# A change to a kernel

A Trainium2 kernel in raw Bass. Each change is traced through the code before it is run; then its result is given, and at the end why.

## The inputs

From the reference program:

~~~python
D_MODEL = 1024
BATCH = 1
SEQ = 1024
DEPTH = 1
DEC_BATCH = 8
DEC_SEQ = 1
PAST_LEN = 2048
PAGE_SIZE = 128
HEADS_A = 16
KV_HEADS_A = 4
GROUP_A = HEADS_A // KV_HEADS_A
HEAD_DIM_A = D_MODEL // HEADS_A
WINDOW = 128
HEADS_B = 4
DK_B = D_MODEL // 2 // HEADS_B
DV_B = D_MODEL // HEADS_B
GATE_RANK = 16
GATE_TEMP = 16.0
GLA_CHUNK = 64
PEER_HEADS = 8
N_KEYS = 128
N_EXPERTS = N_KEYS * N_KEYS
PEER_TOPK = 16
PEER_DKEY = 256
PEER_DHALF = PEER_DKEY // 2
PEER_BLOCK = 256
EPS = 1e-6
COLS = (HEADS_A * HEAD_DIM_A, KV_HEADS_A * HEAD_DIM_A, KV_HEADS_A * HEAD_DIM_A,
        HEADS_B * DK_B, HEADS_B * DK_B, HEADS_B * DV_B, HEADS_B * DV_B,
        GATE_RANK, D_MODEL, D_MODEL)
IN_COLS = sum(COLS)
kernel_name = "hybrid_swa_gla_peer_step"
_drawn_inputs = setup_inputs
def setup_inputs(seed: int = 0) -> dict:
    key = jax.random.key(seed)
    ks = jax.random.split(key, 20)
    f32 = jnp.float32
    nrm = lambda k, shape, scale: jax.random.normal(k, shape, f32) * scale
    return {
        "x_prompt": nrm(ks[0], (BATCH, SEQ, D_MODEL), 1.0),
        "x_sample": nrm(ks[1], (DEC_BATCH, DEC_SEQ, D_MODEL), 1.0),
        "cache_k_win": nrm(ks[2], (DEPTH, DEC_BATCH, WINDOW, KV_HEADS_A, HEAD_DIM_A), 1.0),
        "cache_v_win": nrm(ks[3], (DEPTH, DEC_BATCH, WINDOW, KV_HEADS_A, HEAD_DIM_A), 1.0),
        "state_gla": nrm(ks[4], (DEPTH, DEC_BATCH, HEADS_B, DK_B, DV_B), 1.0),
        "norm1_g": 1.0 + nrm(ks[5], (DEPTH, D_MODEL), 0.05),
        "w_in": nrm(ks[6], (DEPTH, D_MODEL, IN_COLS), D_MODEL ** -0.5),
        "w_gla_gate": nrm(ks[7], (DEPTH, GATE_RANK, HEADS_B * DK_B), GATE_RANK ** -0.5),
        "b_gla_gate": nrm(ks[8], (DEPTH, HEADS_B * DK_B), 0.1),
        "attn_sinks": nrm(ks[9], (DEPTH, HEADS_A), 0.5),
        "gla_norm_g": 1.0 + nrm(ks[10], (DEPTH, DV_B), 0.05),
        "w_out": nrm(ks[11], (DEPTH, D_MODEL, D_MODEL), D_MODEL ** -0.5),
        "norm2_g": 1.0 + nrm(ks[12], (DEPTH, D_MODEL), 0.05),
        "peer_wq": nrm(ks[13], (DEPTH, D_MODEL, PEER_HEADS * PEER_DKEY), D_MODEL ** -0.5),
        "peer_subkeys": nrm(ks[14], (DEPTH, PEER_HEADS, 2, N_KEYS, PEER_DHALF), PEER_DHALF ** -0.5),
        "peer_u": nrm(ks[15], (DEPTH, N_EXPERTS, D_MODEL), D_MODEL ** -0.5),
        "peer_v": nrm(ks[16], (DEPTH, N_EXPERTS, D_MODEL), 0.5),
        "final_norm_g": 1.0 + nrm(ks[17], (D_MODEL,), 0.05),
    }
def setup_inputs(seed=0):
    import zlib
    import numpy as np
    out = dict(_drawn_inputs(seed))
    spreads = {}
    factors = {}
    for name, (base, spread) in spreads.items():
        noise = np.random.default_rng([zlib.crc32(name.encode()), seed]).standard_normal(out[name].shape)
        drawn = base * np.exp(spread * noise) if base else spread * noise
        out[name] = __import__('jax').numpy.asarray(drawn.astype(out[name].dtype))
    for name, factor in factors.items():
        out[name] = (out[name] * factor).astype(out[name].dtype)
    return out
~~~

## The kernel

This version passes the check below. Parts that the changes do not touch are left out, as marked.

~~~python
import numpy as np
import concourse.bass as bass
from concourse import mybir
from contextlib import ExitStack
P = 128
D = 1024
KC = D // P
SEQ = 1024
NS = 8
TILES = SEQ // P
CH = (2, 2, 2, 2)
NCH = len(CH)
TM = max(CH)
# ... lines 14 to 18 left out
HB, DK, DV = 4, 128, 256
# ... lines 20 to 78 left out
SEG_GSIZE = [2 if i >= WHOLE else GROUP for i in range(len(SEGS))]
# ... lines 80 to 122 left out
        self.sem, self.keys, self.n = sem, {k: i + 1 for i, k in enumerate(keys)}, 0
    def at(self, key):
        return self.keys[key]
# ... lines 126 to 131 left out
def pair_jobs(c):
    return [(t, min(2, CH[c] - t), P) for t in range(0, CH[c], 2)] + ([(ST, 1, NS)] if c == SC else [])
def gla_units(c):
    return [(h, t, n) for h in range(HB) for t, n, R in pair_jobs(c) if R == P]
def ga_after(c, n):
    h, t, k = gla_units(c)[n]
    return h if t + k == CH[c] else None
def mixer_order(c):
    NQ = 4 * CH[c]
    at, A, B = [("at", n) for n in range(NQ + 2)], [("factors", n) for n in range(len(gla_units(c)))], [("gla", n) for n in range(len(gla_units(c)))]
    if c == SC:
        at = [at[0]] + [x for n in range(1, NQ + 2) for x in (at[n], ("sat", n - 1))]
# ... lines 144 to 150 stand in the diff
    s = c == SC
    tokens = lambda w: w + 6 * s
    out = [(("norm", i), 12) for i in range(2)]
# ... lines 154 to 160 stand in the diff
    out += [(("q", q), 12) for q in range(HC + 1)] + ([(("sr", g), 18) for g in range(4)] if s else [])
    out += [(("rt", i), 9) for i in range(12)]
    return out
def marks(c):
    if c == 0:
        return {k: 0 for k, _ in stages(c)}
    lo = 0 if c == 1 else SEG_STEP[SEG_OF[FIRST[c - 1]]] - MARGIN
# ... lines 168 to 176 left out
def windows():
    out = [[(0, SAMPLE_IN[i], None), (SAMPLE_OUT, QUADS, "S")] for i in range(2)]
    for i in range(2):
        taken = [(LOAD_AT[n], SEGS[j] != "S" and j < WHOLE - 2 and OUT_AT[j] + 1, j) for n, (j, k) in enumerate(LOADS) if n % 2 == i]
        out.append(sorted(between(taken) + copied(i)))
    for i in range(2):
        out.append(between([(ACC_AT[j], STORE_AT[j] + 1, j) for j in range(i, WHOLE, 2)]))
    return out
def copied(i):
    out = []
    for j in range(i, WHOLE, 2):
        if SEGS[j] != "S":
            loads = [LOAD_AT[n] for n, (k, _) in enumerate(LOADS) if n % 2 == i and k > j]
            out.append((SEG_STEP[j] + (AHEAD if j else LAG), min([SEG_DONE[j]] + loads) - AHEAD, ("n2", j)))
    return out
def between(taken):
    out = [(0, taken[0][0] - AHEAD, None)] if taken[0][0] > AHEAD else []
    for (_, end, j), (begin, _, _) in zip(taken, taken[1:]):
        if end and end + AHEAD < begin - AHEAD:
            out.append((end + AHEAD, begin - AHEAD, j))
    return out
WINDOWS = windows()
def ring_places():
    places, count, last_use = {}, [0] * (RING + EXTRA), [(-1, r) for r in range(RING + EXTRA)]
    opens, closes, order = {}, {}, []
    for q in range(QW + DRAIN):
        rows = [("u", 2 * q + j) for j in range(2)] if q < QW else []
        rows += [("v", 2 * at + j) for at in SUMS[q] if at < QW for j in range(2)]
        for x in rows:
            here = [r for r in range(RING)] + [RING + e for e in range(EXTRA) if any(lo <= q < hi for lo, hi, _ in WINDOWS[e])]
            r = min(here, key=lambda r: last_use[r])
            if r >= RING:
                lo, hi, why = next(w for w in WINDOWS[r - RING] if w[0] <= q < w[1])
# ... lines 210 to 215 left out
            order.append(r)
# ... lines 217 to 222 left out
BY_PE = {"norm": 2.0, "fm": 0.8, "va": 0.8, "at": 1.0, "gate": 2.0, "gla": 1.45, "sgla": 1.3, "rb": 0.0, "gb": 0.0, "mg": 0.0,
         "wo": 0.0, "n2": 0.5, "q": 1.2, "sr": 2.0, "rt": 2.0}
def rows_by_pe():
    rate = [1.0] * QUADS
    for c in range(1, NCH):
        last = None
# ... lines 229 to 237 left out
    for r in rate:
        debt += r
        rows.append(max(0, min(2, int(debt + 0.5))))
# ... lines 241 to 244 left out
    return SEGS[ITEMS[x][0]] == "S" or x % 2 < PE_ROWS[SUM_STEP[x // 2]]
PE_ENDS = [(lambda xs: (xs[0], xs[-1]))([x for x, (j, _) in enumerate(ITEMS) if j == i and by_pe(x)]) for i in range(len(SEGS))]
DVE_ROWS = [[x for x, (j, _) in enumerate(ITEMS) if j == i and not by_pe(x)] for i in range(len(SEGS))]
def unit_point(c, i):
    kind, u = UNITS[i]
    if c == SC and (kind, u) == ("rb", 0):
        return ("sgla", 0)
# ... lines 252 to 258 stand in the diff
    for c in range(NCH):
        NQ = 4 * CH[c]
        tm = lambda kind, u, eng: [((kind, c, u, p[0]), eng) for p in pair_jobs(c)]
        for t, _ in tiles_of(c):
            jobs += [(("nT", c, t, g), "dve") for g in range(2)]
        for b in range(FMB):
            jobs.append((("fm", c, b), "act"))
        jobs += tm("va", 0, "act")
        for what, n in mixer_order(c):
            if what == "at":
                if n < NQ:
                    jobs += [(("S", c, n, g), "dve") for g in range(2)]
                    if n % CH[c] == 0:
                        jobs += tm("vb", n // CH[c], "act")
                if n >= 2:
                    jobs.append((("O", c, n - 2), "dve"))
                if 1 <= n <= NQ:
                    jobs += [(("PT", c, n - 1, g), "act") for g in range(2)]
            if what == "sat":
                jobs += [(k, "sat") for k in {0: [("sS",)], 4: [("sPT",)], 6: [("sO",)], 8: [("sOt", 0), ("sOt", 1)]}.get(n, [])]
            if what == "between":
                if c == SC + 1:
                    jobs += [(("eT",), "dve"), (("gT",), "dve")]
                if c == NCH - 1:
                    jobs.append((("kwin",), "dve"))
            if (what, n) == ("gate", 0):
                jobs += [(("gate", c, h), "dve") for h in range(HB)]
                if c == SC:
# ... lines 287 to 299 stand in the diff
            jobs.append((("kSt",), "dve"))
            for b in range(NS + 1):
                if b < NS:
                    jobs += [(("vB", b, g), "dve") for g in range(2)]
                if b:
                    jobs += [(("ogS", b - 1, g), "dve") for g in range(2)]
        for kind in ("rb", "gb"):
            for u in range(4):
                jobs += tm(kind, u, "act")
        for t, _ in tiles_of(c):
            jobs += [(("uT", c, t, g), "act") for g in range(2)]
        for u in range(4):
            jobs += tm("wo", u, "dve")
        for t, _ in tiles_of(c):
            jobs += [(("n2T", c, t, g), "act") for g in range(2)]
        for q in range(HC + 1):
            jobs += [(("q", c, q), "act")] if q < HC else []
            jobs += [(("s", c, q - 1), "dve")] if q >= 1 else []
        if c == SC:
            jobs += [(("sR", g), "dve") for g in range(4)]
    return jobs
BANKS = 4
FIRST_BANKS = 6
def bank_turns(jobs):
    first = next(i for i, (key, _) in enumerate(jobs) if key == ("nT", 1, 0, 0))
    bank_of, before, last = {}, {}, {}
    for i, (key, _) in enumerate(jobs):
        b = i % FIRST_BANKS if i < first else (i - first) % BANKS
        bank_of[key], before[key], last[b] = b, last.get(b), key
    return bank_of, before, [last[b] for b in range(BANKS, FIRST_BANKS)]
def build(nc, a, o):
# ... lines 331 to 334 left out
    with ctx:
# ... lines 336 to 353 left out
        state = sb("state", [P, HB, DV])
        glag = sb("glag", [P, DV])
        scT = sb("scT", [P, 2, P])
        kdTok = sb("kdTok", [P, 2, P])
# ... lines 358 to 407 left out
        vog = vgb[:, :].rearrange("p (t d) -> p t d", t=TM + 1)
# ... lines 409 to 458 left out
        jobs = psum_jobs()
        full = Signal(sem("full"), [k for k, _ in jobs])
        evac = {e: Signal(sem(f"evac_{e}"), [k for k, who in jobs if who == e]) for e in ("act", "dve", "sat")}
        owner = dict(jobs)
        bank_of, bank_before, bank_last = bank_turns(jobs)
        def B(key):
            return bank[bank_of[key]]
        def room(pe, key):
            before = bank_before[key]
            if before is not None:
                pe.wait_ge(evac[owner[before]].sem, evac[owner[before]].at(before))
            return B(key)
        def emptied(eng, key):
            eng.wait_ge(evac[owner[key]].sem, evac[owner[key]].at(key))
        def filled(eng, key):
            eng.wait_ge(full.sem, full.at(key))
# ... lines 475 to 510 left out
        sc_ready = Signal(sem("sc_ready"), [(c, n, j) for c, n in gk for j in range(gla_units(c)[n][2])])
# ... lines 512 to 582 left out
        def pool_quad(pool, q):
# ... lines 584 to 586 left out
            for kind, x in rows:
# ... lines 588 to 613 left out
                if (kind, x) in OPENS:
# ... lines 615 to 617 left out
                    elif why == "S":
                        pool.wait_ge(d_hs, stored(SC))
                        pool.wait_ge(d_ns, stored(SC))
                        pool.wait_ge(full.sem, full.at(("n2T", SC, ST, 1)))
# ... lines 622 to 675 left out
        def sp_program(sp):
# ... lines 677 to 692 left out
            for c in CC:
                NG = len(gla_units(c))
                for i, (kind, u) in enumerate(UNITS):
# ... lines 696 to 698 left out
                    if n >= WR:
                        last = unit_end(c, i - WR) if i >= WR else unit_end(c - 1, NU + i - WR)
                        sp.wait_ge(full.sem, full.at(last))
# ... lines 702 to 716 left out
                    if c == SC and (kind, u) == ("vb", 3):
                        emptied(sp, ("va", c, 0, ST))
                        sp.wait_ge(full.sem, full.at(("sS",)))
# ... lines 720 to 723 left out
                    if (kind, u) == ("rb", 1) and c == SC:
                        emptied(sp, ("st", c, NG - 1, gla_units(c)[-1][2] - 1))
                        sp.wait_ge(full.sem, full.at(("st", c, NG - 1, gla_units(c)[-1][2] - 1)))
                        for b in range(NS):
                            if b >= S0:
                                quads(MARKS[c][("sgla", b - S0 + 1)])
                                sp.wait_ge(full.sem, full.at(("ogS", b - S0, 1)))
# ... lines 731 to 747 left out
                    if (kind, u) == ("wo", 0):
# ... lines 749 to 752 left out
                        if c == SC:
                            sp.dma_start(vog[0:NS, ST, :], a["xs"]).then_inc(d_r[c], 16)
                        sp.dma_start(g2b, a["g2"].partition_broadcast(P)).then_inc(d_g2, 16)
                    if (kind, u) == ("wq", 1) and c < NCH - 1:
# ... lines 757 to 759 left out
                        sp.dma_start(o["h"][rows, :].rearrange("(t p) d -> p t d", p=P), vog[:, 0:CH[c], :]).then_inc(d_hs, 16)
                        if c == SC:
                            sp.dma_start(o["h"][SEQ:SEQ + NS, :], vog[0:NS, ST, :]).then_inc(d_hs, 16)
# ... lines 763 to 767 left out
                    if (kind, u) == ("wq", 2) and c + 1 < NCH:
                        sp.wait_ge(d_ns, stored(c))
                        sp.wait_ge(full.sem, full.at(("n2T", c, tiles_of(c)[-1][0], 1)))
# ... lines 771 to 778 left out
        def pe_quad(pe, q):
            mm = nc.tensor.matmul
# ... lines 781 to 802 left out
        def pe_sample_attention(pe, i):
            mm, tr = nc.tensor.matmul, nc.tensor.transpose
            if i == 0:
# ... lines 806 to 812 left out
                last.then_inc(full.sem, full.did(("sS",)))
            if i == 4:
                pe.wait_ge(smx.sem, smx.at("p"))
                tr(room(pe, ("sPT",))[:, 0:P], Ps, ident).then_inc(full.sem, full.did(("sPT",)))
            if i == 6:
# ... lines 818 to 824 left out
                last.then_inc(full.sem, full.did(("sO",)))
            if i == 8:
                emptied(pe, ("sO",))
                for g in range(2):
# ... lines 829 to 831 left out
                    last.then_inc(full.sem, full.did(("sOt", g)))
        def pe_sample_gla(pe, beside):
            mm, tr = nc.tensor.matmul, nc.tensor.transpose
# ... lines 835 to 837 left out
            last.then_inc(full.sem, full.did(("kSt",)))
            emptied(pe, ("vb", SC, 3, ST))
            pe.wait_ge(fmz, 1)
            for b in range(NS + 1):
                beside("sgla", b)
                if b < NS:
                    for g in range(2):
                        ps = room(pe, ("vB", b, g))
                        mm(ps[:, :], ident[0:NS, b:b + 1].broadcast_to((NS, P)), vog[0:NS, ST, g * 512:(g + 1) * 512], start=True, stop=True)\
                            .then_inc(full.sem, full.did(("vB", b, g)))
                if b:
                    pe.wait_ge(s0n.sem, s0n.at(b - 1))
                    for g in range(2):
# ... lines 851 to 854 left out
                        last.then_inc(full.sem, full.did(("ogS", b - 1, g)))
        def pe_program(pe):
            mm, tr = nc.tensor.matmul, nc.tensor.transpose
# ... lines 858 to 866 left out
            def token_major(c, kind, u, p):
# ... lines 868 to 875 left out
                last.then_inc(full.sem, full.did(key))
            def unit(c, kind, u):
                weights(c, kind, u)
                for p in pair_jobs(c):
                    token_major(c, kind, u, p)
            def turn(key, t, R, g):
# ... lines 882 to 885 left out
                last.then_inc(full.sem, full.did(key))
            pe.wait_ge(d_cst, 32)
            for c in CC:
                CT, NQ = CH[c] * P, 4 * CH[c]
                wide = CT + (NS if c == SC else 0)
                _, _, E, Qd, E0, _ = recurrence_room(c)
                def beside(*point):
                    if c:
                        quads(MARKS[c][point])
# ... lines 895 to 901 left out
                for b in range(FMB):
# ... lines 903 to 912 left out
                    last.then_inc(full.sem, full.did(("fm", c, b)))
# ... lines 914 to 916 left out
                def attention(n):
                    beside("at", n, 0)
                    if n < NQ:
# ... lines 920 to 922 left out
                        for g in range(2):
                            ps = room(pe, ("S", c, n, g))
                            for i in range(2):
                                last = mm(ps[:, i * 256:(i + 1) * 256], qaT[lo:lo + 64, 4 * Q + 2 * g + i, t * P:(t + 1) * P],
                                          kaT[lo:lo + 64, Q, t * P:(t + 2) * P], start=True, stop=True)
                            last.then_inc(full.sem, full.did(("S", c, n, g)))
                        if n % CH[c] == 0:
                            unit(c, "vb", n // CH[c])
                    if n >= 2:
                        m = n - 2
                        t, q = m // 4, m % 4
                        if m == 0:
                            emptied(pe, ("va", c, 0, pair_jobs(c)[-1][0]))
                        emptied(pe, ("PT", c, m, 1))
                        ps = room(pe, ("O", c, m))
                        for i in range(4):
                            for kb in range(2):
                                j = (2 * (i % 2) + kb) * P
                                last = mm(ps[:, i * HD:(i + 1) * HD], PT[:, m % 2, i // 2, j:j + P], va[:, t + kb, q * HD:(q + 1) * HD],
                                          start=(kb == 0), stop=(kb == 1))
                        last.then_inc(full.sem, full.did(("O", c, m)))
                    beside("at", n, 1)
                    if 1 <= n <= NQ:
                        m = n - 1
                        pe.wait_ge(p_ready.sem, p_ready.at((c, m)))
                        for g in range(2):
# ... lines 949 to 953 left out
                            last.then_inc(full.sem, full.did(("PT", c, m, g)))
                def between():
                    if c == SC + 1:
                        pe.wait_ge(routed.sem, routed.at(SC))
                        tr(room(pe, ("eT",))[:, 0:NS], eidS, ident[0:NS, 0:NS]).then_inc(full.sem, full.did(("eT",)))
                        tr(room(pe, ("gT",))[:, 0:NS], gateS, ident[0:NS, 0:NS]).then_inc(full.sem, full.did(("gT",)))
                    if c == NCH - 1:
# ... lines 961 to 963 left out
                        last.then_inc(full.sem, full.did(("kwin",)))
                def gate_scores():
                    beside("gate", 0)
                    pe.wait_ge(d_par, 96)
                    emptied(pe, ("fm", c, 18))
                    for h in range(HB):
                        ps = room(pe, ("gate", c, h))
                        mm(ps[:, 0:CT], wg[:, h * DK:(h + 1) * DK], zbT[:, 0:CT], start=True, stop=True)\
                            .then_inc(full.sem, full.did(("gate", c, h)))
                    if c == SC:
                        ps = room(pe, ("gateS",))
# ... lines 975 to 985 stand in the diff
                        tok = slice((t0 + j) * P, (t0 + j + 1) * P)
                        for g in range(2):
                            ps = room(pe, ("L", c, n, j, g))
                            for i in range(4):
                                l = 4 * g + i
                                kk, qq = (E[:, l, col], Qd[:, 1 + l, col]) if l < LV else (kbT[:, h, tok], qbT[:, h, tok])
                                last = mm(ps[:, i * P:(i + 1) * P], kk, qq, start=True, stop=True)
                            last.then_inc(full.sem, full.did(("L", c, n, j, g)))
                    ps = room(pe, ("kdT", c, n))
                    for j in range(nt):
                        last = tr(ps[:, j * P:(j + 1) * P], E[:, 7, j * P:(j + 1) * P], ident)
# ... lines 997 to 1018 stand in the diff
                    if what == "sat":
                        pe_sample_attention(pe, n)
                    if what == "between":
                        between()
                    if (what, n) == ("gate", 0):
                        gate_scores()
                    if what == "gla":
                        recurrence(n)
                    if what == "ga":
                        unit(c, "ga", n)
                if c == SC:
                    pe_sample_gla(pe, beside)
                for kind in ("rb", "gb"):
                    for u in range(4):
                        beside(kind, u)
                        unit(c, kind, u)
# ... lines 1035 to 1039 left out
                for t, R in tiles_of(c):
                    emptied(pe, ("uT", c, t, 1))
                for u in range(4):
                    beside("wo", u)
                    unit(c, "wo", u)
# ... lines 1045 to 1050 left out
                for t, R in tiles_of(c):
                    emptied(pe, ("n2T", c, t, 1))
                pe.wait_ge(d_keys, 16 * (c + 1))
                for q in range(HC + 1):
                    beside("q", q)
                    if q < HC:
# ... lines 1057 to 1059 left out
                        for k in range(KC):
                            last = mm(ps[:, 0:wide], w[:, k, (q % 2) * P:(q % 2 + 1) * P], nT[:, k, 0:wide], start=(k == 0), stop=(k == KC - 1))
                        last.then_inc(full.sem, full.did(("q", c, q)))
                    if q >= 1:
                        m = q - 1
                        emptied(pe, ("q", c, m))
                        ps = room(pe, ("s", c, m))
                        for t in range(CH[c]):
                            last = mm(ps[:, t * P:(t + 1) * P], qh[:, m % 2, t * P:(t + 1) * P], keysT[:, m, :], start=True, stop=True)
                        last.then_inc(full.sem, full.did(("s", c, m)))
                if c == SC:
                    for g in range(4):
                        ps = room(pe, ("sR", g))
                        for i in range(4):
                            last = mm(ps[0:NS, i * P:(i + 1) * P], qSs[:, 4 * g + i, :], keysT[:, 4 * g + i, :], start=True, stop=True)
                        last.then_inc(full.sem, full.did(("sR", g)))
# ... lines 1076 to 1078 left out
        def act_quad(act, q):
            A = nc.scalar.activation
            for i, s in enumerate(SEGS):
                if SEG_STEP[i] == q and s != "S":
# ... lines 1083 to 1094 left out
                    A(n2p[:, :], n2, ACT.Copy).then_inc(n2_in.sem, n2_in.did(i))
            for m, (at, x) in GROUP_STEP.items():
                if at + 1 == q:
# ... lines 1098 to 1100 left out
                    A(ag[:, m % 2, 0:width], dg[:, m % 2, 0:width], ACT.Gelu).then_inc(gelu_done, 1)
            for x in [2 * at + j for at in SUMS[q + 1] for j in range(2)]:
# ... lines 1103 to 1109 left out
                A(diag[:, n % DIAGS, :], ident, ACT.Copy, scale=wgt[:, m % 2, at:at + 1]).then_inc(diag_ready, 1)
            for i, s in enumerate(SEGS):
                if SEG_DONE[i] + 1 == q:
# ... lines 1113 to 1119 left out
                    A(fs[0:R, i % 2, 1:2], fs[0:R, i % 2, 0:1], ACT.Sqrt, scale=1.0 / D, bias=epst[0:R, 0:1]).then_inc(y_rms, 1)
        def act_program(act):
            A = nc.scalar.activation
# ... lines 1123 to 1127 left out
            def copy(dst, key, src, scale=1.0):
                A(dst, src, ACT.Copy, scale=scale).then_inc(evac["act"].sem, evac["act"].did(key))
            def norm_stats(c, i, src):
# ... lines 1131 to 1133 left out
                A(rs1[:, :], st1[:, :], ACT.Sqrt, scale=1.0 / D, bias=epst[:, 0:1]).then_inc(ss1.sem, ss1.did((c, i)))
# ... lines 1135 to 1139 left out
            def sigmoid(kind, c, u, p):
                p0, n, R = p
                key = (kind, c, u, p0)
                ps = filled(act, key)
                s = gate_used[key]
                if s >= 2:
                    act.wait_ge(sig_used.sem, sig_used.at(gates_k[s - 2]))
                A(sig[0:R, s % 2, 0:n, :], ps[0:R, 0:n * UC].rearrange("p (i c) -> p i c", i=n), ACT.Silu if kind == "rb" else ACT.Sigmoid)\
                    .then_inc(sig_ready.sem, sig_ready.did(key))
                act.wait_ge(sig_ready.sem, sig_ready.at(key))
                act.sem_inc(evac["act"].sem, evac["act"].did(key))
            def route_exp(c, t, R):
                act.wait_ge(sv_ready.sem, sv_ready.at((c, t)))
                x = gateS if R == NS else gate[:, slot_of(c, t), :]
                A(x, x, ACT.Exp).then_inc(ex_ready.sem, ex_ready.did((c, t)))
            act.wait_ge(init, 1)
            A(smS[:, 0:1], epst[:, :], ACT.Sqrt)
            for c in CC:
# ... lines 1158 to 1160 left out
                def beside(*point):
                    if c:
                        quads(MARKS[c][point])
# ... lines 1164 to 1167 left out
                else:
                    act.wait_ge(squares, 1)
                    A(rs1[:, :], st1[:, :], ACT.Sqrt, scale=1.0 / D, bias=epst[:, 0:1]).then_inc(ss1.sem, ss1.did((0, 0)))
# ... lines 1171 to 1203 left out
                def vb(u):
                    for p0, n, R in pair_jobs(c):
# ... lines 1206 to 1209 left out
                        copy(vog[0:R, p0:p0 + n, u * UC:(u + 1) * UC], key, ps[0:R, 0:n * UC].rearrange("p (i c) -> p i c", i=n))
                if c:
                    act.wait_ge(routed.sem, routed.at(c - 1))
                def attention(n):
# ... lines 1214 to 1217 left out
                    if n < NQ:
# ... lines 1219 to 1221 left out
                        for i in range(4):
                            A(Pb[:, n % 2, i, :], Pb[:, n % 2, i, :], ACT.Exp, bias=nm[:, s, i:i + 1], accum_out=rsum[:, s, i:i + 1])
                        A(esink[:, s, :], sk[:, s, :], ACT.Exp)
                        act.drain()
                        act.sem_inc(p_ready.sem, p_ready.did((c, n)))
                    if n >= 1:
                        for g in range(2):
                            key = ("PT", c, n - 1, g)
                            if n >= 3:
                                act.wait_ge(full.sem, full.at(("O", c, n - 3)))
                            ps = filled(act, key)
                            copy(PT[:, (n - 1) % 2, g, :], key, ps[:, :])
                def sample_softmax():
                    act.wait_ge(smx.sem, smx.at("nm"))
                    A(Ps, Ps, ACT.Exp, bias=smS[:, 1:2], accum_out=smS[:, 3:4])
                    A(smS[:, 4:5], smS[:, 2:3], ACT.Exp)
                    act.drain()
                    act.sem_inc(smp.sem, smp.did("p"))
                def gate_scores():
                    beside("gate", 1)
                    act.wait_ge(y_ready.sem, y_ready.at(c))
                    A(Tt[:, :, 0:CT], Y[:, :, 0:CT], ACT.Abs)
                    if c == SC:
                        act.wait_ge(aS_in, 1)
                        A(tS[:, :, :], yS[:, :, :], ACT.Abs)
                    act.drain()
                    A(Tt[:, :, 0:CT], Tt[:, :, 0:CT], ACT.Exp, scale=-1.0)
                    if c == SC:
                        A(tS[:, :, :], tS[:, :, :], ACT.Exp, scale=-1.0)
                    act.drain()
                    A(Tt[:, :, 0:CT], Tt[:, :, 0:CT], ACT.Ln, bias=1.0).then_inc(t_ready.sem, t_ready.did(c))
                    if c == SC:
                        A(tS[:, :, :], tS[:, :, :], ACT.Ln, bias=1.0).then_inc(aS_out, 1)
                        act.wait_ge(aS_in, 2)
                        A(aS[:, :, :], yS[:, :, :], ACT.Exp, scale=1.0 / GATE_TEMP)
                def decays(n):
                    h, t0, nt = units[n]
                    act.wait_ge(d_ready.sem, d_ready.at((c, n)))
                    if n == 0:
                        act.drain()
                    A(E0[n % 2][:, 0:nt * P], bT[:, h, t0 * P:(t0 + nt) * P], ACT.Exp, scale=1.0 / GATE_TEMP)
                    A(E[:, :, 0:nt * P], E[:, :, 0:nt * P], ACT.Exp, scale=1.0 / GATE_TEMP)
                    act.drain()
                    act.sem_inc(e_ready.sem, e_ready.did((c, n)))
                def recurrence(n):
                    h, t0, nt = units[n]
# ... lines 1268 to 1273 stand in the diff
                    if n:
                        act.wait_ge(full.sem, full.at(("st", c, n - 1, units[n - 1][2] - 1)))
                    copy(kdTok[:, 0:nt, :], key, ps[:, 0:nt * P].rearrange("p (j c) -> p j c", j=nt))
                    beside("gla", n, 3)
                    for j in range(nt):
                        key = ("og", c, n, j)
                        ps = filled(act, key)
                        act.wait_ge(full.sem, full.at(("st", c, n, j)))
                        copy(vog[:, t0 + j, h * DV:(h + 1) * DV], key, ps[:, 0:DV])
# ... lines 1283 to 1291 stand in the diff
                    if (what, n) == ("sat", 3):
                        sample_softmax()
                    if (what, n) == ("gate", 0):
                        gate_scores()
                    if (what, n) == ("gate", 1) and together(c):
                        decays(0)
                    if what == "gla":
                        recurrence(n)
                    if what == "ga":
                        for p in pair_jobs(c):
                            sigmoid("ga", c, n, p)
                if c == SC:
                    act.drain()
                    for b in range(NS):
                        beside("sgla", b)
                        act.wait_ge(d_s0[b % S0], 16 * (b // S0 + 1))
                        for h in range(HB):
                            A(s0[b % S0][:, h, :], s0[b % S0][:, h, :], ACT.Copy, scale=aS[:, h, b:b + 1])
# ... lines 1310 to 1314 left out
                emptied(act, ("st", c, NG - 1, units[-1][2] - 1))
                act.drain()
                for t, R in tiles_of(c):
                    for h in range(HB):
                        A(Pbb[0:R, h * DV:(h + 1) * DV], vog[0:R, t, h * DV:(h + 1) * DV], ACT.Square, accum_out=stO[0:R, t, h:h + 1])
                    act.drain()
                A(rsO[:, :, :], stO[:, :, :], ACT.Sqrt, scale=1.0 / DV, bias=epst[:, 0:1]).then_inc(ssO.sem, ssO.did(c))
                for kind in ("rb", "gb"):
                    for u in range(4):
                        beside(kind, u)
                        for p in pair_jobs(c):
                            sigmoid(kind, c, u, p)
# ... lines 1327 to 1332 left out
                norm_stats(c, 1, vog)
# ... lines 1334 to 1337 left out
                for q in range(HC):
                    beside("q", q)
                    ps = filled(act, ("q", c, q))
                    if q >= 2:
                        act.wait_ge(full.sem, full.at(("s", c, q - 2)))
                    if c == SC:
                        A(qSs[:, q, :], ps[:, CT:CT + NS], ACT.Copy)
# ... lines 1345 to 1352 left out
        def dve_quad(dve, q):
# ... lines 1354 to 1402 left out
            for x in [2 * at + j for at in SUMS[q] for j in range(2)]:
# ... lines 1404 to 1406 left out
                m, before, at = group_of(i, k), DVE_ROWS[i].index(x), k % SEG_GSIZE[i]
# ... lines 1408 to 1548 left out
        def dve_sample_gla(dve, beside, gate_a):
# ... lines 1550 to 1555 left out
            for b in range(NS + 1):
# ... lines 1557 to 1559 left out
                if b < NS:
                    dve.wait_ge(s0a.sem, s0a.at(b))
                    for g in range(2):
                        key = ("vB", b, g)
                        ps = filled(dve, key)
                        for i in range(2):
                            h = 2 * g + i
                            s = s0[b % S0][:, h, :]
                            last = v.scalar_tensor_tensor(s, ps[:, i * DV:(i + 1) * DV], fmS[:, 14 + h, b:b + 1], s, ALU.mult, ALU.add)
# ... lines 1569 to 1578 left out
            v.tensor_copy(vog[0:NS, ST, :], ogS).then_inc(og_ready, 1)
# ... lines 1580 to 1598 left out
        def dve_program(dve):
# ... lines 1600 to 1613 left out
            for c in CC:
# ... lines 1615 to 1617 left out
                def beside(*point):
                    if c:
                        quads(MARKS[c][point])
# ... lines 1621 to 1675 left out
                def attention(n):
                    beside("at", n, 0)
                    if n < NQ:
                        t, q, s = n // 4, n % 4, n % 4
                        for g in range(2):
                            key = ("S", c, n, g)
                            ps = filled(dve, key)
                            if g == 0 and n >= 2:
                                dve.wait_ge(full.sem, full.at(("PT", c, n - 2, 1)))
# ... lines 1685 to 1714 left out
                def between():
# ... lines 1716 to 1754 left out
                def differences(n):
                    h, t0, nt = units[n]
                    b = bT[:, h, t0 * P:(t0 + nt) * P]
                    for l in range(LV):
                        m = (P // 2) >> l
                        e = E[:, l, 0:nt * P].rearrange("p (n two m) -> p n two m", two=2, m=m)
                        bb = b.rearrange("p (n two m) -> p n two m", two=2, m=m)
                        edge = bb[:, :, 0, m - 1:m].broadcast_to((P, nt * P // (2 * m), m))
                        STT(e[:, :, 1, :], bb[:, :, 1, :], 1.0, edge, ALU.mult, ALU.subtract)
                        STT(e[:, :, 0, :], edge, 1.0, bb[:, :, 0, :], ALU.mult, ALU.subtract)
                    b2 = b.rearrange("p (j t) -> p j t", j=nt)
                    TT(E[:, 7, 0:nt * P].rearrange("p (j t) -> p j t", j=nt), b2[:, :, P - 1:P].broadcast_to((P, nt, P)), b2, ALU.subtract)
                    dve.drain()
                    dve.sem_inc(d_ready.sem, d_ready.did((c, n)))
                def gate_a(n):
                    if n >= 0 and ga_after(c, n) is not None:
                        branch_gate(ga_after(c, n))
                def branch_gate(u):
                    for p0, np_, R in pair_jobs(c):
                        key = ("ga", c, u, p0)
# ... lines 1775 to 1777 left out
                def factors(n):
                    h, t0, nt = units[n]
                    w = nt * P
                    beside("gla", n, 0)
                    dve.wait_ge(e_ready.sem, e_ready.at((c, n)))
                    if n:
                        dve.wait_ge(full.sem, full.at(("og", c, n - 1, units[n - 1][2] - 1)))
                    qb = qbT[:, h:h + 1, t0 * P:t0 * P + w]
                    STT(Qd[:, 1:8, 0:w], E[:, 0:7, 0:w], 1.0, qb.broadcast_to((P, 7, w)), ALU.mult, ALU.mult)
                    TT(Qd[:, 0:1, 0:w], E0[n % 2][:, 0:w].rearrange("p (o t) -> p o t", o=1), qb, ALU.mult)
                    dve.drain()
                    kb = kbT[:, h:h + 1, t0 * P:t0 * P + w]
                    STT(E[:, :, 0:w], E[:, :, 0:w], 1.0, kb.broadcast_to((P, 8, w)), ALU.mult, ALU.mult).then_inc(k_ready.sem, k_ready.did((c, n)))
                def recurrence(n):
                    h, t0, nt = units[n]
                    for j in range(nt):
                        beside("gla", n, 1 + j)
                        for g in range(2):
                            key = ("L", c, n, j, g)
                            ps = filled(dve, key)
                            done(TT(M1[:, 4 * g:4 * g + 4, :], ps[:, :].rearrange("p (l t) -> p l t", l=4), masks[:, 4 * g:4 * g + 4, :],
                                    ALU.mult), key)
                        dve.drain()
                        v.tensor_reduce(scT[:, j, :], M1.rearrange("p l t -> p t l"), axis=AX.X, op=ALU.add)\
                            .then_inc(sc_ready.sem, sc_ready.did((c, n, j)))
                        dve.drain()
# ... lines 1804 to 1812 stand in the diff
                        differences(n + 1)
                    beside("gla", n, 5)
                for what, n in mixer_order(c):
                    if what == "at":
                        attention(n)
                    if what == "between":
                        between()
                    if (what, n) == ("gate", 0):
# ... lines 1821 to 1825 left out
                    if what == "gla":
                        recurrence(n)
                    if what == "ga":
# ... lines 1829 to 1832 left out
                if c != SC and not together(c):
                    gate_a(NG - 1)
                if c == SC:
                    dve_sample_gla(dve, beside, lambda: gate_a(NG - 1))
# ... lines 1837 to 1840 left out
                for u in range(4):
                    beside(*(("rb", u + 1) if u < 3 else ("gb", 0)))
                    for p0, n, R in pair_jobs(c):
                        key = ("rb", c, u, p0)
                        x = vog[0:R, p0:p0 + n, u * UC:(u + 1) * UC]
# ... lines 1846 to 1850 left out
                        STT(x, x, 1.0, glag[0:R, :].rearrange("p (i d) -> p i d", i=1).broadcast_to((R, n, DV)), ALU.mult, ALU.mult)
                dve.drain()
                for u in range(4):
                    beside(*(("gb", u + 1) if u < 3 else ("mg", 0)))
                    for p0, n, R in pair_jobs(c):
                        key = ("gb", c, u, p0)
                        dve.wait_ge(sig_ready.sem, sig_ready.at(key))
                        x = vog[0:R, p0:p0 + n, u * UC:(u + 1) * UC]
# ... lines 1859 to 1865 left out
                for u in range(4):
                    beside(*(("wo", u + 1) if u < 3 else ("n2", 0)))
                    for p0, n, R in pair_jobs(c):
# ... lines 1869 to 1940 left out
    at = HA * HD
# ... lines 1942 to 1986 left out
~~~

## The check

Each version is built for the chip and then run in the instruction-level simulator with its race detector on. The run must end, and the outputs must be finite and agree with the reference within bounds. A version can fail by a data race, a semaphore race, a deadlock, NaN or inf, wrong values, a read of memory that it has not written, or a refusal by the build. The simulator fills memory that was never written with NaN and refuses most reads of bytes that still belong to an earlier tile.

## Change 1, to the kernel above

~~~diff
--- before.py
+++ after.py
@@ -144,7 +144,7 @@
     if c or CH[c] != 2:
         return at + [("between", 0), ("gate", 0), ("gate", 1)] + [x for pair in zip(A, B) for x in pair]
     return [("gate", 0), at[0], at[1], ("gate", 1), at[2], A[0], at[3], B[0], at[4], A[1], at[5], B[1], at[6], A[2], at[7], B[2],
-            A[3], at[8], B[3], at[9]] + [("ga", u) for u in range(4)] + [("between", 0)]
+            A[3], at[8], ("ga", 0), B[3], at[9]] + [("ga", u) for u in range(1, 4)] + [("between", 0)]
 def together(c):
     return ("between", 0) == mixer_order(c)[-1]
 def stages(c):
@@ -154,7 +154,7 @@
     out += [(("fm", b), 13 if c == SC + 1 else 10) for b in range(FMB)] + [(("va", 0), tokens(10))]
     out += [(("at", n, i), (tokens(10) if i == 0 and n % CH[c] == 0 else 10) + 3 * s) for n in range(4 * CH[c] + 2) for i in range(2)]
     out += [(("gate", i), 13) for i in range(3)]
-    out += [(("gla", n, i), tokens(10) if i == 4 and ga_after(c, n) is not None else 10) for n in range(len(gla_units(c))) for i in range(6)]
+    out += [(("gla", n, i), tokens(10) if i == 0 and ga_after(c, n) is not None else 10) for n in range(len(gla_units(c))) for i in range(6)]
     out += [(("sgla", b), 14) for b in range(NS + 1)] if s else []
     out += [(("rb", u), tokens(13)) for u in range(4)] + [(("gb", u), tokens(13)) for u in range(4)] + [(("mg", 0), 10)]
     out += [(("wo", u), tokens(13)) for u in range(4)] + [(("n2", i), 10) for i in range(2)]
@@ -252,7 +252,7 @@
     if kind == "vb":
         return ("at", CH[c] * u, 0)
     if kind == "ga":
-        return ("gla", next(n for n in range(len(gla_units(c))) if ga_after(c, n) == u), 5)
+        return ("gla", next(n for n in range(len(gla_units(c))) if ga_after(c, n) == u), 0)
     return {"fm": ("fm", 2 * u), "wq": ("q", 2 * u)}.get(kind, (kind, u))
 def psum_jobs():
     jobs = []
@@ -287,13 +287,13 @@
                     jobs.append((("gateS",), "dve"))
             if what == "gla":
                 h, t0, nt = gla_units(c)[n]
+                if ga_after(c, n) is not None and not together(c):
+                    jobs += tm("ga", ga_after(c, n), "act")
                 for j in range(nt):
                     jobs += [(("L", c, n, j, g), "dve") for g in range(2)]
-                jobs += [(("kdT", c, n), "act")]
-                for j in range(nt):
-                    jobs += [(("og", c, n, j), "act"), (("st", c, n, j), "dve")]
-                if ga_after(c, n) is not None and not together(c):
-                    jobs += tm("ga", ga_after(c, n), "act")
+                jobs += [(("kdT", c, n), "act"), (("og", c, n, 0), "act")]
+                jobs += [(("st", c, n, j), "dve") for j in range(nt)]
+                jobs += [(("og", c, n, j), "act") for j in range(1, nt)]
             if what == "ga":
                 jobs += tm("ga", n, "act")
         if c == SC:
@@ -975,11 +975,13 @@
                         for h in range(HB):
                             last = mm(ps[:, h * NS:(h + 1) * NS], wg[:, h * DK:(h + 1) * DK], fmS[0:RANK, 18, :], start=True, stop=True)
                         last.then_inc(full.sem, full.did(("gateS",)))
-                before = []
+                newest = {}
                 def recurrence(n):
                     h, t0, nt = gla_units(c)[n]
                     emptied(pe, ("vb", c, h if together(c) else 3, pair_jobs(c)[-1][0]))
                     beside("gla", n, 0)
+                    if ga_after(c, n) is not None and not together(c):
+                        unit(c, "ga", ga_after(c, n))
                     pe.wait_ge(k_ready.sem, k_ready.at((c, n)))
                     for j in range(nt):
                         col = slice(j * P, (j + 1) * P)
@@ -997,22 +999,23 @@
                     last.then_inc(full.sem, full.did(("kdT", c, n)))
                     beside("gla", n, 2)
                     emptied(pe, ("kdT", c, n))
-                    for j in range(nt):
-                        v = vog[:, t0 + j, h * DV:(h + 1) * DV]
+                    def output(j, last):
                         ps = room(pe, ("og", c, n, j))
                         pe.wait_ge(sc_ready.sem, sc_ready.at((c, n, j)))
-                        mm(ps[:, 0:DV], scT[:, j, :], v, start=True, stop=False)
-                        if before:
-                            emptied(pe, ("st", *before[-1]))
-                        before.append((c, n, j))
+                        mm(ps[:, 0:DV], scT[:, j, :], vog[:, t0 + j, h * DV:(h + 1) * DV], start=True, stop=False)
+                        if last is not None:
+                            emptied(pe, ("st", *last))
                         mm(ps[:, 0:DV], Qd[:, 0, j * P:(j + 1) * P], state[:, h, :], start=False, stop=True)\
                             .then_inc(full.sem, full.did(("og", c, n, j)))
+                    output(0, newest.get(h))
+                    for j in range(nt):
                         ps = room(pe, ("st", c, n, j))
-                        mm(ps[:, 0:DV], kdTok[:, j, :], v, start=True, stop=True)\
+                        mm(ps[:, 0:DV], kdTok[:, j, :], vog[:, t0 + j, h * DV:(h + 1) * DV], start=True, stop=True)\
                             .then_inc(full.sem, full.did(("st", c, n, j)))
-                    if ga_after(c, n) is not None and not together(c):
-                        beside("gla", n, 4)
-                        unit(c, "ga", ga_after(c, n))
+                    beside("gla", n, 3)
+                    for j in range(1, nt):
+                        output(j, (c, n, j - 1))
+                    newest[h] = (c, n, nt - 1)
                 for what, n in mixer_order(c):
                     if what == "at":
                         attention(n)
@@ -1268,6 +1271,10 @@
                     if n == 0 and not together(c):
                         beside("gla", 0, 0)
                         decays(0)
+                    if ga_after(c, n) is not None and not together(c):
+                        beside("gla", n, 0)
+                        for p in pair_jobs(c):
+                            sigmoid("ga", c, ga_after(c, n), p)
                     beside("gla", n, 2)
                     key = ("kdT", c, n)
                     ps = filled(act, key)
@@ -1283,9 +1290,6 @@
                     beside("gla", n, 5)
                     if n + 1 < NG:
                         decays(n + 1)
-                    if ga_after(c, n) is not None and not together(c):
-                        for p in pair_jobs(c):
-                            sigmoid("ga", c, ga_after(c, n), p)
                 for what, n in mixer_order(c):
                     if what == "at" and n <= NQ:
                         attention(n)
@@ -1804,9 +1808,12 @@
                     if not together(c):
                         gate_a(n - 1)
                     for j in range(nt):
-                        beside("gla", n, 3 + j)
+                        if j:
+                            beside("gla", n, 2 + nt)
                         key = ("st", c, n, j)
                         ps = filled(dve, key)
+                        if j:
+                            dve.wait_ge(full.sem, full.at(("og", c, n, j)))
                         done(STT(state[:, h, :], state[:, h, :], E0[n % 2][:, j * P + P - 1:j * P + P], ps[:, 0:DV], ALU.mult, ALU.add), key)
                         dve.drain()
                     if n + 1 < NG:
~~~

### Trace

1. The diff, hunk by hunk.
 - `mixer_order`: for chunk 0, `("ga", 0)` moves between `at[8]` and `B[3]`.
 - `stages` and `unit_point`: the heavier weight and the `ga` point move to `("gla", n, 0)`.
 - `psum_jobs`: in a non-together chunk the `ga` jobs come first in a unit. The tail becomes `kdT`, `og 0`, `st 0`, `st 1`, `og 1`. PSUM bank assignment follows this list.
 - PE `recurrence`: `unit(c, "ga", ...)` moves ahead of the `k_ready` wait. `before` becomes `newest`, keyed by head. `output` is split out, and `beside("gla", n, 3)` is added.
 - ACT `recurrence`: `sigmoid("ga", ...)` moves from the end to before the `kdT` copy.
 - DVE `recurrence`: the second state update gains a wait on `og`, and its beside points change.

2. Shapes. `CH = (2, 2, 2, 2)`, so `pair_jobs(c)` gives `(0, 2, P)`, and for `c == SC` also `(ST, 1, NS)`. `gla_units(c)` keeps `R == P` only, giving four units with h = 0..3, t = 0, nt = 2. `ga_after(c, n)` is therefore n for every unit. `together` is true only where the order ends in `("between", 0)`, which is chunk 0.

3. Do the three orders agree for one unit of a non-together chunk? The jobs are ga, L00, L01, L10, L11, kdT, og0, st0, st1, og1. PE issues ga, the four L, kdT, `output(0, ...)`, st0, st1, `output(1, ...)`. ACT evacuates ga, kdT, og0, og1. DVE evacuates the L tiles, st0, st1. Each counter's order matches its key list.

4. State hazards. `output(0, newest.get(h))` finds None here, because each head has one unit per chunk and `newest` is reset per chunk. Is the state from the previous chunk then read unguarded? ACT's end-of-mixer line `emptied(act, ("st", c, NG - 1, ...))` waits for that chunk's last state update, and the next chunk's PE work depends on later ACT evacuations. DVE updates are in order, and the evac count covers all heads. This closes for c to c+1.
 Within the unit, og0 reads the old state. DVE's update for j = 0 waits for `st 0`, which PE issues after og0; the Trainium skill says matmuls complete in program order. og1 waits on `emptied(pe, ("st", c, n, 0))`, and the j = 1 update waits on full at og1. Both directions are covered.

5. Does the new og1 wait form a cycle on its own? PE issues st1 before og1, and of the state updates og1 needs only st0's evacuation. DVE evacuates st0 before it waits for og1. ACT's og0 copy waits for `st 0`, already issued, and its og1 copy waits for `st 1`, issued before og1. In banks, og1 lies four jobs after kdT, and kdT's evacuation is already awaited by `emptied(pe, ("kdT", c, n))`. No cycle arises.

6. Chunk 0's earlier `ga 0`. By `at[8]` PE has issued O(0) to O(6). Gate 0 would need tiles m = 0 and m = 4 if unit u gates quad u; the body of `branch_gate` is left out. PE, ACT and job list all follow `mixer_order`. No fault is visible.

7. Which chunk is SC? Chunk 0's list indexes `at[0]..at[9]`, which would pick up `sat` entries if `c == SC`, so SC is not 0. All its jobs come after `("nT", 1, 0, 0)`, so `bank_turns` gives `(i - first) % BANKS` with `BANKS = 4`.

8. Banks for a unit of SC. `tm("ga", ...)` adds two jobs. With the first at bank 0: `ga(n, 0)` is 0, `ga(n, ST)` is 1, L00 is 2, L01 is 3, L10 is 0, L11 is 1. Hence `room(pe, ("L", SC, n, 1, 0))` waits for ACT's evacuation of `("ga", SC, n, 0)`. In the former order the `ga` jobs came after og and st, so this unit's L tiles never waited for its own gates.

9. When can ACT evacuate `ga(n, 0)`? `sigmoid` runs `if s >= 2: act.wait_ge(sig_used.sem, sig_used.at(gates_k[s - 2]))` before its activation and the evac increment. `sig` has two slots (`s % 2`). The definitions of `gate_used` and `gates_k` are left out; with gates numbered in issue order, unit 0 of SC takes s = k and k + 1, and unit 1 takes k + 2 and k + 3. So `ga(1, 0)` waits for the use of `ga(0, 0)`.

10. Who releases `ga(0, 0)`? DVE's `branch_gate(0)`, reached through `gate_a(n - 1)` with n = 1 in DVE `recurrence(1)`. That call stands after the loop over j that runs `ps = filled(dve, key)` for all four L tiles of unit 1. Is there an earlier call? `gate_a(0)` in `recurrence(0)` would need n - 1 = 0, but there n - 1 = -1 and `n >= 0` stops it. The later calls concern `NG - 1` = 3.

11. Run unit 1 of SC. PE issues `ga(1, 0)`, `ga(1, ST)`, L00 and L01, then stops at L10 for ACT. ACT, after `decays(1)`, stops in `sigmoid` for DVE's use of `ga(0, 0)`. DVE finishes `factors(1)` and L00/L01, then stops at `filled` for L10. The cycle is PE to ACT to DVE to PE. The skill states that ScalarE and VectorE queues are strict FIFO, so neither engine can pass its wait.

12. Is anything stopping unit 1 from being reached? Unit 0's gates need only slots used by the previous chunk's `gb` gates, which DVE consumes in that chunk. Its L10 can therefore get a bank, and `gate_a(-1)` does nothing. In the other non-together chunks there is one `ga` job per unit, so `ga(n)` waits for `ga(n - 2)`, consumed in `recurrence(n - 1)`. Only SC closes the cycle.

13. Weighing. The state reordering is guarded and legal; no race or value fault appears before SC. The cycle in unit 1 of SC holds on every schedule, since each wait precedes its release in a program-ordered stream. The one unseen piece is the numbering in `gates_k`, for which the two-slot `s - 2` rule leaves little alternative. The forecast is that the run stops in a deadlock.

Verdict before the run: it deadlocks (chance of passing: 5 in 100).

### Result

The version deadlocked.

~~~text
DeadlockException: Deadlock detected!
simulate(): machine quiescent with 43 timeline(s) still parked — deadlock:
  core 0 I-11740: parked on SemWait { wait: SyncWait { sync_type: semaphore, id: 101, ant_name: Some("evac_act"), wait_mode: sem_ge_imm, wait_value: Some(227), wait_reg: None }, receive_overhead_ns: 29 }
  core 0 I-16929: parked on SemWait { wait: SyncWait { sync_type: semaphore, id: 154, ant_name: Some("sig_used"), wait_mode: sem_ge_imm, wait_value: Some(25), wait_reg: None }, receive_overhead_ns: 8 }
  core 0 I-22550: parked on SemWait { wait: SyncWait { sync_type: semaphore, id: 100, ant_name: Some("full"), wait_mode: sem_ge_imm, wait_value: Some(429), wait_reg: None }, receive_overhead_ns: 7 }
[cut]
~~~

## Trying a fix

Step 11's cycle, with SC = 2. `evac_act` 227 is `("ga", 2, 1, 0)`, awaited by PE before L10; `sig_used` 25 is the use of `("ga", 2, 0, 0)`, awaited by ACT; `full` 429 is `("L", 2, 1, 1, 0)`, awaited by DVE. DVE must gate before its L loop.

~~~diff
--- before.py
+++ after.py
@@ -1795,4 +1795,6 @@
                 def recurrence(n):
                     h, t0, nt = units[n]
+                    if not together(c):
+                        gate_a(n - 1)
                     for j in range(nt):
                         beside("gla", n, 1 + j)
@@ -1806,6 +1808,4 @@
                             .then_inc(sc_ready.sem, sc_ready.did((c, n, j)))
                         dve.drain()
-                    if not together(c):
-                        gate_a(n - 1)
                     for j in range(nt):
                         if j:
~~~

`gate_a(n - 1)` needs only sigmoids that ACT issued one unit earlier, so both `sig` slots come free before DVE waits for any L tile of unit n. Gate order and all counts stay the same. The left-out body of `branch_gate` could share scratch with `M1`, and the changed beside points in later units could hide another cycle. Neither is likely. Chance of passing: 84 in 100.

The patched version passed the check.

The run confirms that the earlier `gate_a(n - 1)` cures the cycle in the simulator; the patched version was not run on a chip. "DVE must gate before its L loop" is too strong: the call has to stand before `filled` for L10, so a place after j = 0 would also do. The patch gives up letting the unit's first L products precede the gate, in every chunk but chunk 0. The forecast's scratch risk guessed at `branch_gate`.

## Why change 1 failed

The deciding rule comes from the code: a release must not sit behind a wait that depends on it. The Trainium skill adds that ScalarE and VectorE are strict FIFO, so a chip would hang too. Before the change the unit's L tiles preceded its ga jobs, and `gate_a(n - 1)` came before the st waits, so slot use was released in time.

The trace in hindsight. Steps 8 to 11 decided the case, and they hold. Step 13 is wrong in calling the numbering the one unseen piece: the release of `sig_used` inside `branch_gate` is left out too, and the patched version, which moves only the `gate_a` call, fits that reading. Step 9 assumed the numbering in `gates_k`, which is left out; the first run's `sig_used` value agrees with it, since 24 gates precede SC's if SC is chunk 2. That count and the ones behind the other two values are inferred, with the unprinted `FMB` and `HC` taken as 19 and 16. Step 12's limit to SC fits the message, whose three printed waits all fall in SC's unit 1. Step 6 rested on the left-out body of `branch_gate`; the patched version keeps that order of chunk 0 and passed, so that doubt is settled for the simulator. The guarded state order of steps 4 and 5 also stands in the patched version.

To carry over. When jobs move in a shared PSUM rotation, take each chunk whose jobs per unit differ and follow every new bank predecessor through its evacuating engine's own waits. Check that the release of each such wait does not depend, through program order or another engine, on the consumer's wait for the tile that takes that bank.
